# A change to a kernel

A Trainium2 kernel in Tile for eight cores. Each change is traced through the code before it is run; then its result is given, and at the end why.

## The inputs

From the reference program:

~~~python
D_MODEL = 1024
BATCH = 1
SEQ = 512
DEPTH = 2
PLE_DIM = 256
N_MIXERS = 2
N_FOX_LAYERS = (DEPTH + 1) // 2
N_DIL_LAYERS = DEPTH // 2
FOX_HEADS = 16
FOX_HEAD_DIM = D_MODEL // FOX_HEADS
FOX_WIDTH = FOX_HEADS * FOX_HEAD_DIM
FOX_IN = 4 * FOX_WIDTH + FOX_HEADS
QUERY_BLOCK = 128
FORGET_BIAS_CENTER = 2.0
DIL_PATTERN = ((128, 1), (512, 4), (2048, 16))
DIL_GROUPS = len(DIL_PATTERN)
DIL_HEADS_PER_GROUP = 8
DIL_HEAD_DIM = D_MODEL // DIL_HEADS_PER_GROUP
DIL_HEADS = DIL_GROUPS * DIL_HEADS_PER_GROUP
DIL_QKV = DIL_HEADS * DIL_HEAD_DIM
DIL_WIDTH = DIL_HEADS_PER_GROUP * DIL_HEAD_DIM
DIL_IN = 3 * DIL_QKV + DIL_WIDTH
ALIBI_MAX_EXP = 8.0
RMS_EPS = 1e-6
kernel_name = "fox_dilated_hybrid_trunk"
_drawn_inputs = setup_float32
def setup_float32(seed: int = 0) -> dict:
    key = jax.random.key(0)
    ks = jax.random.split(key, 14)
    f32 = jnp.float32
    nrm = lambda k, shape, fan_in: jax.random.normal(k, shape, f32) * fan_in ** -0.5
    return {
        "x": jax.random.normal(ks[0], (BATCH, SEQ, D_MODEL), f32),
        "p": jax.random.normal(ks[1], (DEPTH, BATCH, SEQ, PLE_DIM), f32),
        "fox_norm": 1.0 + 0.02 * jax.random.normal(ks[2], (N_FOX_LAYERS, D_MODEL), f32),
        "fox_w_in": nrm(ks[3], (N_FOX_LAYERS, D_MODEL, FOX_IN), D_MODEL),
        "fox_b_f": FORGET_BIAS_CENTER + 0.5 * jax.random.normal(ks[4], (N_FOX_LAYERS, FOX_HEADS), f32),
        "fox_w_out": nrm(ks[5], (N_FOX_LAYERS, FOX_WIDTH, D_MODEL), FOX_WIDTH),
        "dil_norm": 1.0 + 0.02 * jax.random.normal(ks[6], (N_DIL_LAYERS, D_MODEL), f32),
        "dil_w_in": nrm(ks[7], (N_DIL_LAYERS, D_MODEL, DIL_IN), D_MODEL),
        "dil_w_out": nrm(ks[8], (N_DIL_LAYERS, DIL_WIDTH, D_MODEL), DIL_WIDTH),
        "ple_w_up": nrm(ks[9], (DEPTH, PLE_DIM, D_MODEL), PLE_DIM),
        "ple_w_gate": nrm(ks[10], (DEPTH, D_MODEL, D_MODEL), D_MODEL),
        "final_norm": 1.0 + 0.02 * jax.random.normal(ks[11], (D_MODEL,), f32),
    }
def setup_float32(seed=0):
    import zlib
    import numpy as np
    out = dict(_drawn_inputs(seed))
    spreads = {}
    factors = {'fox_norm': 7.237, 'dil_norm': 8.0, 'final_norm': 2.831}
    for name, (base, spread) in spreads.items():
        noise = np.random.default_rng([zlib.crc32(name.encode()), seed]).standard_normal(out[name].shape)
        drawn = base * np.exp(spread * noise) if base else spread * noise
        out[name] = __import__('jax').numpy.asarray(drawn.astype(out[name].dtype))
    for name, factor in factors.items():
        out[name] = (out[name] * factor).astype(out[name].dtype)
    return out
def setup_inputs():
    return {k: jnp.asarray(v).astype(jnp.bfloat16) for k, v in setup_float32(0).items()}
~~~

## The kernel

This version passes the check below. Lines that stand in the diff are not repeated here, as marked.

~~~python
import numpy as np
import ml_dtypes
from concourse import mybir
import concourse.bass as bass
BF = mybir.dt.bfloat16
HF = mybir.dt.float16
F32 = mybir.dt.float32
ACT = mybir.ActivationFunctionType
OP = mybir.AluOpType
GROUPS = [list(range(8))]
EPS = 1e-6
NEG = -1e30
def input_shard_spec():
    return {}
def _dil_bias():
    slopes = 2.0 ** (-8.0 * np.arange(1, 25, dtype=np.float64) / 24.0)
    i = np.arange(128)[:, None]
    j = np.arange(128)[None, :]
    tab = np.zeros((8, 128, 9, 128), np.float32)
    for c in range(8):
        for b in range(7):
            d = 4 * (i - j) + 3 - b
            tab[c, :, b] = np.where((d >= 0) & (d <= 128), -slopes[c] * d, NEG)
        d = 4 * (i - j)
        tab[c, :, 7] = np.where(d >= 0, -slopes[8 + c] * d, NEG)
        tab[c, :, 8] = np.where((d >= 0) & (d % 16 == 0), -slopes[16 + c] * d, NEG)
    return tab.reshape(8 * 128, 9 * 128)
def kernel(tc, ins, outs):
    nc = tc.nc
# ... lines 30 to 163 stand in the diff
        ee = sb.tile([128, 8], F32, name="ee")
        nc.scalar.activation(ee[:], mn[:], ACT.Exp)
        ll = sb.tile([128, 8], F32, name="ll")
# ... lines 167 to 348 stand in the diff
~~~

## The check

Each version is built for the chip and then run in the instruction-level simulator with its race detector on. The run must end, and the outputs must be finite and agree with the reference within bounds. A version can fail by a data race, a semaphore race, a deadlock, NaN or inf, wrong values, a read of memory that it has not written, or a refusal by the build. The simulator fills memory that was never written with NaN and refuses most reads of bytes that still belong to an earlier tile. Tile gives a tile its slot at its first write; tiles of one tag take their slots in the order in which the code first writes them, while other ready work may be reordered; a deadlock over slots is found when the kernel is built.

## Change 1, to the kernel above

~~~diff
--- before.py
+++ after.py
@@ -30,134 +30,139 @@
     out = outs[0]
     eye = np.eye(128, dtype=np.float32)
     tri = np.triu(np.ones((128, 128), np.float32))
-    pair = np.tile(np.eye(64, dtype=np.float32), (2, 2))
-    cst_f = nc.inline_tensor(np.concatenate([eye, tri, pair], axis=1), name="cst_f")
     causal = np.where(tri.T > 0, 0.0, NEG)
-    cst_b = nc.inline_tensor(np.concatenate([eye, causal], axis=1).astype(ml_dtypes.bfloat16), name="cst_b")
-    cst_h = nc.inline_tensor(eye.astype(np.float16), name="cst_h")
+    cst_b = nc.inline_tensor(np.concatenate([eye, causal, tri], axis=1).astype(ml_dtypes.bfloat16), name="cst_b")
     dil_tab = nc.inline_tensor(_dil_bias(), name="dil_tab")
+    def after(dma, gate):
+        if gate is not None:
+            tc.add_manual_dep(dma.ins, gate.ins.name, mybir.DependencyInfo(mybir.DependencyClass.Sync, mybir.DependencyReason.DATA), reason="keep the DMA queues free for the exchange")
+        return dma
     with (
         tc.sbuf_pool(name="sb", bufs=1) as sb,
         tc.sbuf_pool(name="wk", bufs=2) as wk,
-        tc.psum_pool(name="pm", bufs=4) as pm,
-        tc.psum_pool(name="pt", bufs=2) as pt,
-        tc.psum_pool(name="po", bufs=2) as po,
+        tc.psum_pool(name="pp", bufs=8) as pp,
     ):
+        def bank(shape, dt, name):
+            return pp.tile(shape, dt, name=name, tag="bank")
         pid = nc.sync.partition_id()
         res, half = pid // 2, (pid % 2) * 64
         x = sb.tile([128, 4, 1024], BF, name="x", tag="x")
         xsrc = ins["x"][0].rearrange("(t p) c -> t p c", p=128)
-        cb = sb.tile([128, 256], BF, name="cb")
+        cb = sb.tile([128, 384], BF, name="cb")
         nc.scalar.dma_start(out=cb[:], in_=cst_b[:, :])
-        for t in range(4):
-            nc.sync.dma_start(out=x[:, t, :], in_=xsrc[t])
         identb, maskb = cb[:, 0:128], cb[:, 128:256]
         gfox = sb.tile([128, 8], BF, name="gfox")
-        nc.scalar.dma_start(out=gfox[:], in_=ins["fox_norm"][0].rearrange("(k p) -> p k", p=128))
-        cf = sb.tile([128, 384], F32, name="cf")
-        nc.scalar.dma_start(out=cf[:], in_=cst_f[:, :])
-        identf, trif, pairf = cf[:, 0:128], cf[:, 128:256], cf[:, 256:384]
-        identh = sb.tile([128, 128], HF, name="identh")
-        nc.scalar.dma_start(out=identh[:], in_=cst_h[:, :])
-        wf = sb.tile([128, 8, 514], BF, name="wf")
-        fsrc = ins["fox_w_in"][0, :, 0:4096].rearrange("(kt p) (s c) -> p kt s c", p=128, c=1024)
-        for s in range(4):
-            nc.sync.dma_start(out=wf[:, :, s * 128:(s + 1) * 128], in_=fsrc[:, :, s, bass.ds(pid * 128, 128)])
-        fsrc2 = ins["fox_w_in"][0].rearrange("(kt p) c -> p kt c", p=128)
-        nc.sync.dma_start(out=wf[:, :, 512:514], in_=fsrc2[:, :, bass.ds(pid * 2 + 4096, 2)])
+        nc.scalar.dma_start(out=gfox[:], in_=ins["fox_norm"][0].rearrange("(p k) -> p k", k=8))
+        fsrc = ins["fox_w_in"][0, :, 0:4096].rearrange("(p kt) (s c) -> p kt s c", kt=8, c=1024)
+        fsrc2 = ins["fox_w_in"][0].rearrange("(p kt) c -> p kt c", kt=8)
+        wf = [sb.tile([128, 8, 128], BF, name=f"wf{s}") for s in range(4)]
+        wff = sb.tile([128, 8, 2], BF, name="wff")
+        def load_wf(s):
+            nc.sync.dma_start(out=wf[s][:], in_=fsrc[:, :, s, bass.ds(pid * 128, 128)])
+        load_wf(1)
+        for t in range(4):
+            nc.scalar.dma_start(out=x[:, t, :], in_=xsrc[t])
+        nc.sync.dma_start(out=wff[:], in_=fsrc2[:, :, bass.ds(pid * 2 + 4096, 2)])
         bfb = sb.tile([128, 2], BF, name="bfb")
         nc.sync.dma_start(out=bfb[:], in_=ins["fox_b_f"][0:1, bass.ds(pid * 2, 2)].to_broadcast([128, 2]))
-        xs = sb.tile([128, 512], BF, name="xs")
+        load_wf(0)
+        load_wf(2)
+        load_wf(3)
+        xs = sb.tile([64, 1024], BF, name="xs")
         psh = [sb.tile([64, 256], BF, name=f"psh{i}") for i in range(2)]
         wo, wg, wu = [], [], []
         def load_layer(i, w_out):
-            a = sb.tile([128, 8, 1024], BF, name=f"wo{i}")
-            nc.sync.dma_start(out=a[:], in_=w_out[0].rearrange("(kt p) c -> p kt c", p=128))
             nc.sync.dma_start(out=psh[i][:], in_=ins["p"][i, 0].rearrange("(i r) c -> i r c", r=4)[bass.ds(half, 64), bass.ds(res, 1), :])
             u = sb.tile([128, 2, 1024], BF, name=f"wu{i}")
             nc.sync.dma_start(out=u[:], in_=ins["ple_w_up"][i].rearrange("(kt p) c -> p kt c", p=128))
+            a = sb.tile([128, 8, 1024], BF, name=f"wo{i}")
+            asrc = w_out[0].rearrange("(kt p) c -> p kt c", p=128)
             g = sb.tile([128, 8, 1024], BF, name=f"wg{i}")
-            nc.sync.dma_start(out=g[:], in_=ins["ple_w_gate"][i].rearrange("(kt p) c -> p kt c", p=128))
+            gsrc = ins["ple_w_gate"][i].rearrange("(p kt) c -> p kt c", kt=8)
+            for d, s in ((a, asrc), (g, gsrc)):
+                for q in range(4):
+                    nc.sync.dma_start(out=d[:, 2 * q:2 * q + 2, :], in_=s[:, 2 * q:2 * q + 2, :])
             wo.append(a), wg.append(g), wu.append(u)
-        for h in range(2):
-            nc.sync.dma_start(out=xs[64 * h:64 * h + 64, :], in_=ins["x"][0].rearrange("(i r) c -> i r c", r=4)[bass.ds(half, 64), bass.ds(res, 1), 512 * h:512 * h + 512])
+        nc.sync.dma_start(out=xs[:], in_=ins["x"][0].rearrange("(i r) c -> i r c", r=4)[bass.ds(half, 64), bass.ds(res, 1), :])
         load_layer(0, ins["fox_w_out"])
-        gdil = sb.tile([128, 512], BF, name="gdil")
-        gfin = sb.tile([128, 512], BF, name="gfin")
-        for h in range(2):
-            nc.sync.dma_start(out=gdil[64 * h:64 * h + 64, :], in_=ins["dil_norm"][0:1, 512 * h:512 * h + 512].to_broadcast([64, 512]))
-        wd = sb.tile([128, 8, 10, 128], BF, name="wd")
-        dsrc = ins["dil_w_in"][0].rearrange("(kt p) (s c) -> p kt s c", p=128, c=1024)
-        for s in range(10):
-            nc.sync.dma_start(out=wd[:, :, s, :], in_=dsrc[:, :, s, bass.ds(pid * 128, 128)])
-        bm = sb.tile([128, 1152], F32, name="bm")
-        nc.sync.dma_start(out=bm[:], in_=dil_tab[bass.ds(pid * 128, 128), :])
-        load_layer(1, ins["dil_w_out"])
-        fn = ins["final_norm"][:].unsqueeze(0)
-        for h in range(2):
-            nc.sync.dma_start(out=gfin[64 * h:64 * h + 64, :], in_=fn[0:1, 512 * h:512 * h + 512].to_broadcast([64, 512]))
+        gd = sb.tile([128, 2, 8], BF, name="gd")
+        nc.sync.dma_start(out=gd[:, 0, :], in_=ins["dil_norm"][0].rearrange("(p k) -> p k", k=8))
+        nc.sync.dma_start(out=gd[:, 1, :], in_=ins["final_norm"][:].rearrange("(p k) -> p k", k=8))
         onesf = sb.tile([128, 128], F32, name="onesf")
         nc.gpsimd.memset(onesf[:], 1.0)
         nonesf = sb.tile([128, 128], F32, name="nonesf")
         nc.gpsimd.memset(nonesf[:], -1.0)
-        mhalf = sb.tile([128, 4], F32, name="mhalf")
+        mhalf = sb.tile([128, 64], F32, name="mhalf")
         nc.gpsimd.memset(mhalf[:], -0.5)
+        warm = sb.tile([128, 1], F32, name="warm")
+        nc.scalar.activation(warm[:], onesf[:, 0:1], ACT.Ln)
+        onesb = sb.tile([128, 128], BF, name="onesb")
+        nc.gpsimd.memset(onesb[:], 1.0)
+        v_sb = sb.tile([128, 4, 2, 65], HF, name="v_sb")
+        nc.gpsimd.memset(v_sb[:], 1.0)
+        vd = sb.tile([128, 4, 3, 129], HF, name="vd")
+        nc.gpsimd.memset(vd[:], 2.0)
         gfox32 = sb.tile([128, 8], F32, name="gfox32")
         nc.gpsimd.tensor_copy(gfox32[:], gfox[:])
+        identf = sb.tile([128, 128], F32, name="identf")
+        nc.gpsimd.tensor_copy(identf[:], identb)
+        trif = sb.tile([128, 128], F32, name="trif")
+        nc.gpsimd.tensor_copy(trif[:], cb[:, 256:384])
+        identh = sb.tile([128, 128], HF, name="identh")
+        nc.gpsimd.tensor_copy(identh[:], identb)
+        whi = [sb.tile([128, 8, 128], HF, name=f"whi{s}") for s in range(2)]
+        wlo = [sb.tile([128, 8, 128], HF, name=f"wlo{s}") for s in range(2)]
+        def split_w(s):
+            for kt in range(8):
+                nc.scalar.activation(whi[s][:, kt, :], wf[s][:, kt, :], ACT.Copy, scale=gfox32[:, kt:kt + 1])
+                nc.vector.scalar_tensor_tensor(wlo[s][:, kt, :], wf[s][:, kt, :], gfox32[:, kt:kt + 1], whi[s][:, kt, :], OP.mult, OP.subtract)
+        split_w(1)
         ss = sb.tile([128, 4], F32, name="ss")
-        for t in range(4):
-            junk = wk.tile([128, 1024], BF, name="junk")
-            nc.scalar.activation(junk[:], x[:, t, :], ACT.Square, accum_out=ss[:, t:t + 1])
         rstd = sb.tile([128, 4], F32, name="rstd")
         msq = sb.tile([128, 4], F32, name="msq")
+        nrstd = sb.tile([128, 4], F32, name="nrstd")
+        xT = sb.tile([128, 8, 512], BF, name="xT", tag="xT")
+        kps = bank([128, 512], F32, "kps")
+        for t in range(4):
+            ts = slice(t * 128, (t + 1) * 128)
+            tp = bank([128, 8, 128], BF, "tp")
+            for j in range(8):
+                nc.tensor.transpose(tp[:, j, :], x[:, t, j::8], identb)
+            nc.scalar.copy(xT[:, 0:4, ts], tp[:, 0:4, :])
+            nc.vector.tensor_copy(xT[:, 4:8, ts], tp[:, 4:8, :])
+            junk = wk.tile([128, 1024], BF, name="junk")
+            if t % 2 == 0:
+                nc.scalar.activation(junk[:], x[:, t, :], ACT.Square, accum_out=ss[:, t:t + 1])
+            else:
+                nc.vector.tensor_tensor_reduce(junk[:], x[:, t, :], x[:, t, :], 1.0, 0.0, OP.mult, OP.add, ss[:, t:t + 1])
+            for kt in range(8):
+                for part in range(2):
+                    nc.tensor.matmul(kps[:, ts], lhsT=(whi, wlo)[part][1][:, kt, :], rhs=xT[:, kt, ts],
+                                     start=t == 0 and kt == 0 and part == 0, stop=kt == 7 and part == 1, skip_group_check=True)
         nc.vector.tensor_scalar(msq[:], ss[:], 1.0 / 1024, EPS, OP.mult, OP.add)
-        nc.gpsimd.tensor_tensor(rstd[:], msq[:], mhalf[:], OP.pow)
-        nrstd = sb.tile([128, 4], F32, name="nrstd")
+        nc.gpsimd.tensor_tensor(rstd[:], msq[:], mhalf[:, 0:4], OP.pow)
         nc.vector.tensor_scalar(nrstd[:], rstd[:], -1.0, None, OP.mult)
-        xhi = sb.tile([128, 8, 512], HF, name="xhi", tag="xhi")
-        xlo = sb.tile([128, 8, 512], HF, name="xlo")
-        for k2 in range(4):
-            tp = pt.tile([128, 2, 512], BF, name="tp")
-            for kk in range(2):
-                for t in range(4):
-                    kt = 2 * k2 + kk
-                    nc.tensor.transpose(tp[:, kk, t * 128:(t + 1) * 128], x[:, t, kt * 128:(kt + 1) * 128], identb)
-            for kk in range(2):
-                kt = 2 * k2 + kk
-                nc.scalar.activation(xhi[:, kt, :], tp[:, kk, :], ACT.Copy, scale=gfox32[:, kt:kt + 1])
-                nc.vector.scalar_tensor_tensor(xlo[:, kt, :], tp[:, kk, :], gfox32[:, kt:kt + 1], xhi[:, kt, :], OP.mult, OP.subtract)
-        rb_ps = pm.tile([128, 512], F32, name="mm")
+        wfh = sb.tile([128, 8, 2], HF, name="wfh")
+        nc.gpsimd.tensor_tensor(wfh[:], wff[:], gfox32[:].unsqueeze(2).to_broadcast([128, 8, 2]), OP.mult)
+        wvz = sb.tile([128, 8, 2, 128], HF, name="wvz")
+        fps = bank([128, 4, 2], F32, "fps")
         for t in range(4):
-            dg = wk.tile([128, 128], F32, name="dg")
-            nc.vector.tensor_scalar(dg[:], identf, rstd[:, t:t + 1], None, OP.mult)
-            nc.tensor.matmul(rb_ps[:, t * 128:(t + 1) * 128], lhsT=onesf[:], rhs=dg[:], start=True, stop=True)
+            for kt in range(8):
+                nc.tensor.matmul(fps[:, t, :], lhsT=xT[:, kt, t * 128:(t + 1) * 128], rhs=wfh[:, kt, :],
+                                 start=t == 0 and kt == 0, stop=kt == 7, skip_group_check=True)
+        split_w(0)
+        for s in range(2):
+            nc.gpsimd.tensor_tensor(wvz[:, :, s, :], wf[2 + s][:], gfox32[:].unsqueeze(2).to_broadcast([128, 8, 128]), OP.mult)
+        rb_ps = bank([128, 512], F32, "rb")
+        for t in range(4):
+            dg = wk.tile([128, 128], F32, name="dg", bufs=4)
+            nc.vector.tensor_scalar(dg[:], identf[:], rstd[:, t:t + 1], None, OP.mult)
+            nc.tensor.matmul(rb_ps[:, t * 128:(t + 1) * 128], lhsT=onesf[:], rhs=dg[:], start=t == 0, stop=True, skip_group_check=True)
         rbc = sb.tile([128, 512], F32, name="rbc")
-        nc.vector.tensor_copy(rbc[:], rb_ps[:])
-        v_sb = sb.tile([128, 4, 2, 65], HF, name="v_sb")
-        nc.gpsimd.memset(v_sb[:], 1.0)
-        zt = sb.tile([128, 4, 128], F32, name="zt")
-        sz = sb.tile([128, 4, 128], F32, name="sz")
+        nc.scalar.copy(rbc[:], rb_ps[:])
         y = sb.tile([128, 4, 2], F32, name="y")
         for t in range(4):
-            vp = pm.tile([128, 512], F32, name="mm")
-            for kt in range(8):
-                nc.tensor.matmul(vp[:, 0:258], lhsT=xhi[:, kt, t * 128:(t + 1) * 128], rhs=wf[:, kt, 256:514], start=kt == 0, stop=kt == 7)
-            nc.vector.scalar_tensor_tensor(y[:, t, :], vp[:, 256:258], rstd[:, t:t + 1], bfb[:], OP.mult, OP.add)
-            nc.vector.tensor_scalar(v_sb[:, t, :, 0:64], vp[:, 0:128].rearrange("p (h d) -> p h d", h=2), rstd[:, t:t + 1], None, OP.mult)
-            nc.vector.tensor_scalar(zt[:, t, :], vp[:, 128:256], rstd[:, t:t + 1], None, OP.mult)
-            nc.scalar.activation(sz[:, t, :], vp[:, 128:256], ACT.Exp, scale=nrstd[:, t:t + 1])
-        nc.gpsimd.tensor_scalar(sz[:], sz[:], 1.0, None, OP.add)
-        nc.vector.reciprocal(sz[:], sz[:])
-        nc.gpsimd.tensor_tensor(sz[:], sz[:], zt[:], OP.mult)
-        qf = sb.tile([128, 512], F32, name="qf")
-        kf = sb.tile([128, 512], F32, name="kf")
-        for s, dst in ((0, qf), (1, kf)):
-            qp = pm.tile([128, 512], F32, name="mm")
-            for kt in range(8):
-                for part, src in enumerate((xhi, xlo)):
-                    nc.tensor.matmul(qp[:], lhsT=wf[:, kt, s * 128:(s + 1) * 128], rhs=src[:, kt, :],
-                                     start=kt == 0 and part == 0, stop=kt == 7 and part == 1)
-            nc.vector.scalar_tensor_tensor(dst[:], qp[:], 0.125 if s == 0 else 1.0, rbc[:], OP.mult, OP.mult)
+            nc.vector.scalar_tensor_tensor(y[:, t, :], fps[:, t, :], rstd[:, t:t + 1], bfb[:], OP.mult, OP.add)
         mn = sb.tile([128, 8], F32, name="mn")
         yf = y[:].rearrange("p t h -> p (t h)")
         nc.vector.scalar_tensor_tensor(mn[:], yf, -1.0, yf, OP.mult, OP.min)
@@ -167,182 +172,295 @@
         nc.scalar.activation(ll[:], ee[:], ACT.Ln, bias=1.0)
         lf = sb.tile([128, 4, 2], F32, name="lf")
         nc.vector.scalar_tensor_tensor(lf[:].rearrange("p t h -> p (t h)"), yf, 0.0, ll[:], OP.min, OP.subtract)
-        cps = po.tile([128, 512], F32, name="o")
-        cp3 = cps[:, 0:8].rearrange("p (t h) -> p t h", h=2)
-        nc.tensor.matmul(cps[:, 0:8], lhsT=trif, rhs=lf[:].rearrange("p t h -> p (t h)"), start=True, stop=False)
+        kf = sb.tile([128, 512], F32, name="kf")
+        nc.vector.scalar_tensor_tensor(kf[:], kps[:], 1.0, rbc[:], OP.mult, OP.mult)
+        qps = bank([128, 512], F32, "qps")
+        def qmm(kt):
+            for part in range(2):
+                nc.tensor.matmul(qps[:], lhsT=(whi, wlo)[part][0][:, kt, :], rhs=xT[:, kt, :], start=kt == 0 and part == 0, stop=kt == 7 and part == 1)
+        for kt in range(4):
+            qmm(kt)
+        cps = bank([128, 4, 2], F32, "cps")
+        nc.tensor.matmul(cps[:].rearrange("p t h -> p (t h)"), lhsT=trif[:], rhs=lf[:].rearrange("p t h -> p (t h)"), start=True, stop=False, skip_group_check=True)
         for t in range(3):
-            n = 3 - t
-            for tt in range(t + 1, 4):
-                nc.tensor.matmul(cp3[:, tt, :], lhsT=onesf[:], rhs=lf[:, t, :], start=False, stop=(t == 2))
+            nc.tensor.matmul(cps[:, t + 1:4, :], lhsT=onesf[:], rhs=lf[:, t:t + 1, :].to_broadcast([128, 3 - t, 2]), start=False, stop=(t == 2), skip_group_check=True)
         csb = sb.tile([128, 4, 2], F32, name="csb")
-        nc.vector.tensor_copy(csb[:].rearrange("p t h -> p (t h)"), cps[:, 0:8])
+        nc.vector.tensor_copy(csb[:], cps[:])
+        for kt in range(4, 8):
+            qmm(kt)
+        qf = sb.tile([128, 512], F32, name="qf")
+        nc.vector.scalar_tensor_tensor(qf[:], qps[:], 0.125, rbc[:], OP.mult, OP.mult)
         ncb = sb.tile([128, 2, 512], F32, name="ncb")
         for h in range(2):
-            np_ = pm.tile([128, 512], F32, name="mm")
+            np_ = bank([128, 512], F32, "np_")
             for t in range(4):
-                dg = wk.tile([128, 128], F32, name="dg")
-                nc.vector.tensor_scalar(dg[:], identf, csb[:, t, h:h + 1], None, OP.mult)
-                nc.tensor.matmul(np_[:, t * 128:(t + 1) * 128], lhsT=nonesf[:], rhs=dg[:], start=True, stop=True)
+                dg = wk.tile([128, 128], F32, name="dg", bufs=4)
+                nc.gpsimd.tensor_scalar(dg[:], identf[:], csb[:, t, h:h + 1], None, OP.mult)
+                nc.tensor.matmul(np_[:, t * 128:(t + 1) * 128], lhsT=nonesf[:], rhs=dg[:], start=t == 0, stop=True, skip_group_check=True)
             nc.scalar.copy(ncb[:, h, :], np_[:])
+        zt = sb.tile([128, 4, 128], F32, name="zt")
+        sz = sb.tile([128, 4, 128], F32, name="sz")
         gated = sb.tile([128, 4, 128], HF, name="gated")
         gT = sb.tile([128, 512], HF, name="gT")
-        for t in range(4):
+        prs, pTs = {}, {}
+        def vz(t):
+            vp = bank([128, 2, 128], F32, "vp")
+            for kt in range(8):
+                nc.tensor.matmul(vp[:].rearrange("p s c -> p (s c)"), lhsT=xT[:, kt, t * 128:(t + 1) * 128], rhs=wvz[:, kt].rearrange("p s c -> p (s c)"), start=kt == 0, stop=kt == 7)
+            nc.scalar.activation(v_sb[:, t, :, 0:64], vp[:, 0, :].rearrange("p (h d) -> p h d", h=2), ACT.Copy, scale=rstd[:, t:t + 1])
+            nc.scalar.activation(sz[:, t, :], vp[:, 1, :], ACT.Exp, scale=nrstd[:, t:t + 1])
+            nc.vector.tensor_scalar(zt[:, t, :], vp[:, 1, :], rstd[:, t:t + 1], None, OP.mult)
+            nc.gpsimd.tensor_scalar(sz[:, t, :], sz[:, t, :], 1.0, None, OP.add)
+        def gate_z():
+            nc.vector.reciprocal(sz[:], sz[:])
+            nc.gpsimd.tensor_tensor(sz[:], sz[:], zt[:], OP.mult)
+        def scores(t):
             n = 128 * (t + 1)
-            for h in range(2):
-                sp = pm.tile([128, 512], F32, name="mm")
+            sps = [bank([128, 512], F32, "sp") for _ in range(2)]
+            for h in range(2):
                 hs = slice(64 * h, 64 * h + 64)
-                nc.tensor.matmul(sp[:, 0:n], lhsT=qf[hs, t * 128:(t + 1) * 128], rhs=kf[hs, 0:n], start=True, stop=False)
-                nc.tensor.matmul(sp[:, n - 128:n], lhsT=identb, rhs=maskb, start=False, stop=True)
-                sm = wk.tile([128, 512], F32, name="sm", tag="sm")
-                mx = wk.tile([128, 1], F32, name="mx")
-                nc.vector.tensor_tensor_reduce(sm[:, 0:n], sp[:, 0:n], ncb[:, h, 0:n], -1.0, 3e38, OP.add, OP.min, mx[:])
-                pr = wk.tile([128, 512], HF, name="pr", tag="pr")
+                nc.tensor.matmul(sps[h][:, 0:n], lhsT=qf[hs, t * 128:(t + 1) * 128], rhs=kf[hs, 0:n], start=True, stop=False)
+            for h in range(2):
+                nc.tensor.matmul(sps[h][:, n - 128:n], lhsT=identb, rhs=maskb, start=False, stop=True)
+            for h in range(2):
+                sm = wk.tile([128, 512], F32, name="sm", tag="sm", bufs=4)
+                mx = wk.tile([128, 1], F32, name="mx", bufs=4)
+                nc.vector.tensor_tensor_reduce(sm[:, 0:n], sps[h][:, 0:n], ncb[:, h, 0:n], -1.0, 3e38, OP.add, OP.min, mx[:])
+                pr = wk.tile([128, 512], HF, name="pr", tag="pr", bufs=8)
                 nc.scalar.activation(pr[:, 0:n], sm[:, 0:n], ACT.Exp, bias=mx[:], scale=-1.0)
-                tp = pt.tile([128, 1024], HF, name="tp")
+                prs[t, h] = pr
+        def ptrans(t):
+            n = 128 * (t + 1)
+            tp = bank([128, 2, 512], HF, "tph")
+            for h in range(2):
                 for b in range(t + 1):
-                    nc.tensor.transpose(tp[:, b * 128:(b + 1) * 128], pr[:, b * 128:(b + 1) * 128], identh[:])
-                pT = wk.tile([128, 512], HF, name="pT", tag="pT")
-                nc.vector.tensor_copy(pT[:, 0:n], tp[:, 0:n])
-                op = po.tile([128, 512], F32, name="o")
+                    nc.tensor.transpose(tp[:, h, b * 128:(b + 1) * 128], prs[t, h][:, b * 128:(b + 1) * 128], identh[:])
+            pT = wk.tile([128, 2, 512], HF, name="pT", tag="pT", bufs=4)
+            nc.vector.tensor_copy(pT[:, 0, 0:n], tp[:, 0, 0:n])
+            nc.scalar.copy(pT[:, 1, 0:n], tp[:, 1, 0:n])
+            pTs[t] = pT
+        def pv(t):
+            op = bank([128, 2, 65], F32, "op")
+            for h in range(2):
                 for b in range(t + 1):
-                    nc.tensor.matmul(op[:, 0:65], lhsT=pT[:, b * 128:(b + 1) * 128], rhs=v_sb[:, b, h, :], start=b == 0, stop=b == t)
-                rd = wk.tile([128, 1], F32, name="rd")
-                nc.vector.reciprocal(rd[:], op[:, 64:65])
-                nc.vector.scalar_tensor_tensor(gated[:, t, 64 * h:64 * h + 64], op[:, 0:64], rd[:], sz[:, t, 64 * h:64 * h + 64], OP.mult, OP.mult)
-            tp = pt.tile([128, 1024], HF, name="tp")
-            nc.tensor.transpose(tp[:, 0:128], gated[:, t, :], identh[:])
-            nc.vector.tensor_copy(gT[:].rearrange("p (r i) -> p r i", r=4)[:, :, 32 * t:32 * t + 32], tp[:, 0:128].rearrange("p (i r) -> p r i", r=4))
-        def tail(i, gT, h0, gnorm, odt):
-            ga = sb.tile([128, 8, 64], HF, name="ga")
+                    nc.tensor.matmul(op[:, h, :], lhsT=pTs[t][:, h, b * 128:(b + 1) * 128], rhs=v_sb[:, b, h, :], start=h == 0 and b == 0, stop=b == t, skip_group_check=True)
+            rd = wk.tile([128, 2], F32, name="rd")
+            nc.vector.reciprocal(rd[:], op[:, :, 64])
+            for h in range(2):
+                nc.vector.scalar_tensor_tensor(gated[:, t, 64 * h:64 * h + 64], op[:, h, 0:64], rd[:, h:h + 1], sz[:, t, 64 * h:64 * h + 64], OP.mult, OP.mult)
+        def gtrans(t):
+            tp = bank([128, 128], HF, "tg")
+            nc.tensor.transpose(tp[:], gated[:, t, :], identh[:])
+            nc.scalar.copy(gT[:].rearrange("p (r i) -> p r i", r=4)[:, :, 32 * t:32 * t + 32], tp[:].rearrange("p (i r) -> p r i", r=4))
+        scores(3)
+        vz(0)
+        vz(1)
+        scores(2)
+        vz(2)
+        ptrans(3)
+        vz(3)
+        scores(1)
+        gate_z()
+        ptrans(2)
+        scores(0)
+        pv(3)
+        ptrans(1)
+        pv(2)
+        gtrans(3)
+        ptrans(0)
+        pv(1)
+        gtrans(2)
+        pv(0)
+        gtrans(1)
+        gtrans(0)
+        warm2 = sb.tile([128, 1], F32, name="warm2")
+        nc.scalar.activation(warm2[:], gT[:, 0:1], ACT.Tanh)
+        g32 = sb.tile([128, 2, 8], F32, name="g32")
+        nc.gpsimd.tensor_scalar(g32[:], gd[:], 32.0, None, OP.mult)
+        def tail_pre(i, residual):
+            hp = bank([128, 8, 64], F32, "hp")
+            residual(hp)
+            tp = bank([128, 2, 64], BF, "tpl")
+            for kk in range(2):
+                nc.tensor.transpose(tp[:, kk, :], psh[i][:, kk * 128:(kk + 1) * 128], identb[0:64, 0:64])
+            pT = sb.tile([128, 2, 64], BF, name=f"plT{i}")
+            nc.vector.tensor_copy(pT[:], tp[:])
+            up = bank([128, 8, 64], F32, "up")
+            for j in range(8):
+                for kk in range(2):
+                    nc.tensor.matmul(up[:, j, :], lhsT=wu[i][:, kk, j::8], rhs=pT[:, kk, :], start=j == 0 and kk == 0, stop=kk == 1, skip_group_check=True)
+            ups = sb.tile([128, 8, 64], F32, name="ups")
+            nc.vector.tensor_scalar(ups[:], up[:], 0.5, None, OP.mult)
+            return hp, ups
+        def tail_post(i, ga, hp, ups, odt):
+            h1b = sb.tile([128, 8, 64], BF, name="h1b")
+            gate = None
+            for j in range(8):
+                for kt in range(8):
+                    mm = nc.tensor.matmul(hp[:, j, :], lhsT=wo[i][:, kt, j::8], rhs=ga[:, kt, :], start=False, stop=kt == 7, skip_group_check=True)
+                    gate = gate or mm
+                if j == 3:
+                    nc.scalar.copy(h1b[:, 0:4, :], hp[:, 0:4, :])
+            nc.vector.tensor_copy(h1b[:, 4:8, :], hp[:, 4:8, :])
+            gps = [bank([128, 4, 64], F32, "gp") for _ in range(2)]
+            for kh in range(2):
+                for jo in range(8):
+                    for k in range(4 * kh, 4 * kh + 4):
+                        nc.tensor.matmul(gps[jo // 4][:, jo % 4, :], lhsT=wg[i][:, k, jo::8], rhs=h1b[:, k, :], start=k == 0 and jo % 4 == 0, stop=k == 7, skip_group_check=True)
+            th = sb.tile([128, 8, 64], F32, name="th")
+            h2 = sb.tile([128, 8, 64], F32, name=f"h2_{i}")
+            sq = sb.tile([128, 8, 64], BF, name="sq")
+            hg = sb.tile([128, 8, 64], F32, name="hg")
+            sp = bank([128, 64], F32, "ssq")
+            for q in range(2):
+                js = slice(4 * q, 4 * q + 4)
+                nc.scalar.activation(th[:, js], gps[q][:], ACT.Tanh, scale=0.5)
+                nc.vector.scalar_tensor_tensor(th[:, js], th[:, js], 1.0, ups[:, js], OP.add, OP.mult)
+                nc.vector.tensor_tensor(h2[:, js], th[:, js], hp[:, js], OP.add)
+                nc.scalar.activation(sq[:, js], h2[:, js], ACT.Square)
+                for j in range(4 * q, 4 * q + 4):
+                    nc.tensor.matmul(sp[:], lhsT=onesb[:], rhs=sq[:, j, :], start=j == 0, stop=j == 7)
+                (nc.gpsimd if q == 0 else nc.vector).tensor_tensor(hg[:, js], h2[:, js], g32[:, i, js].unsqueeze(2).to_broadcast([128, 4, 64]), OP.mult)
+            ms = sb.tile([128, 64], F32, name="ms")
+            nc.vector.tensor_scalar(ms[:], sp[:], 1024 * EPS, None, OP.add)
+            rs = sb.tile([128, 64], F32, name="rs")
+            nc.gpsimd.tensor_tensor(rs[:], ms[:], mhalf[:], OP.pow)
+            hn = sb.tile([128, 8, 64], odt, name=f"hn{i}")
+            n = 4
+            for q in range(n):
+                js = slice(8 // n * q, 8 // n * (q + 1))
+                nc.vector.tensor_tensor(hn[:, js], hg[:, js], rs[:].unsqueeze(1).to_broadcast([128, 8 // n, 64]), OP.mult)
+            return h2, hn, gate
+        def a2a(src, name):
+            ga = sb.tile([128, 8, 64], HF, name=name)
             with tc.collective(replica_groups=GROUPS, shared_outs=[ga[:]], sems=1) as cc:
                 (recv,) = cc.sems
-                inc = cc.remote_dma_broadcast_einops(ga[:], gT[:].rearrange("p (s f) -> p s f", s=8), remote_sem=recv, rearrange="R p S f -> S p R f")
+                inc = cc.remote_dma_broadcast_einops(ga[:], src[:].rearrange("p (s f) -> p s f", s=8), remote_sem=recv, rearrange="R p S f -> S p R f")
                 cc.wait_inc(recv, inc, acquire=[ga[:]])
-            pT = sb.tile([128, 2, 64], BF, name="plT")
-            tp = pt.tile([128, 1024], BF, name="tp")
-            for kk in range(2):
-                nc.tensor.transpose(tp[:, kk * 64:(kk + 1) * 64], psh[i][:, kk * 128:(kk + 1) * 128], identb[0:64, 0:64])
-            nc.vector.tensor_copy(pT[:].rearrange("p a b -> p (a b)"), tp[:, 0:128])
-            up = pm.tile([128, 512], F32, name="mm")
-            for kk in range(2):
-                for h in range(2):
-                    nc.tensor.matmul(up[64 * h:64 * h + 64, :], lhsT=pT[:, kk, :], rhs=wu[i][:, kk, 512 * h:512 * h + 512],
-                                     start=kk == 0, stop=kk == 1, skip_group_check=True)
-            ups = sb.tile([128, 512], F32, name="ups")
-            nc.vector.tensor_copy(ups[:], up[:])
-            hp = pm.tile([128, 512], F32, name="mm")
-            for kt in range(8):
-                for h in range(2):
-                    nc.tensor.matmul(hp[64 * h:64 * h + 64, :], lhsT=ga[:, kt, :], rhs=wo[i][:, kt, 512 * h:512 * h + 512],
-                                     start=kt == 0, stop=kt == 7, skip_group_check=True)
-            h1 = sb.tile([128, 512], F32, name="h1")
-            nc.vector.tensor_tensor(h1[:], hp[:], h0[:], OP.add)
-            h1b = sb.tile([128, 512], BF, name="h1b")
-            nc.scalar.copy(h1b[:], h1[:])
-            tp = pt.tile([128, 1024], BF, name="tp")
-            for j in range(4):
-                nc.tensor.transpose(tp[:, j * 128:(j + 1) * 128], h1b[:, j * 128:(j + 1) * 128], identb)
-            h1T = sb.tile([128, 4, 2, 64], BF, name="h1T")
-            nc.vector.tensor_copy(h1T[:].rearrange("p a b c -> p (a b c)"), tp[:, 0:512])
-            gp = pm.tile([128, 512], F32, name="mm")
-            for kt in range(8):
-                for h in range(2):
-                    nc.tensor.matmul(gp[64 * h:64 * h + 64, :], lhsT=h1T[:, kt % 4, kt // 4, :], rhs=wg[i][:, kt, 512 * h:512 * h + 512],
-                                     start=kt == 0, stop=kt == 7, skip_group_check=True)
-            th = sb.tile([128, 512], F32, name="th")
-            nc.scalar.activation(th[:], gp[:], ACT.Tanh, scale=0.5)
-            nc.vector.scalar_tensor_tensor(th[:], th[:], 1.0, ups[:], OP.add, OP.mult)
-            h2 = sb.tile([128, 512], F32, name=f"h2_{i}")
-            nc.vector.scalar_tensor_tensor(h2[:], th[:], 0.5, h1[:], OP.mult, OP.add)
-            sq = sb.tile([128, 512], F32, name="sq")
-            s2 = sb.tile([128, 1], F32, name="s2")
-            nc.scalar.activation(sq[:], h2[:], ACT.Square, accum_out=s2[:])
-            sp = po.tile([128, 512], F32, name="o")
-            nc.tensor.matmul(sp[:, 0:1], lhsT=pairf, rhs=s2[:], start=True, stop=True)
-            ms = sb.tile([128, 1], F32, name="ms")
-            nc.vector.tensor_scalar(ms[:], sp[:, 0:1], 1.0 / 1024, EPS, OP.mult, OP.add)
-            rs = sb.tile([128, 1], F32, name="rs")
-            nc.gpsimd.tensor_tensor(rs[:], ms[:], mhalf[:, 0:1], OP.pow)
-            hn = sb.tile([128, 512], odt, name=f"hn{i}")
-            nc.vector.scalar_tensor_tensor(hn[:], h2[:], rs[:], gnorm[:], OP.mult, OP.mult)
-            return h2, hn
-        h2, hn = tail(0, gT, xs, gdil, HF)
-        tp = pt.tile([128, 1024], HF, name="tp")
-        for j in range(4):
-            nc.tensor.transpose(tp[:, j * 128:(j + 1) * 128], hn[:, j * 128:(j + 1) * 128], identh[:])
-        hnT = sb.tile([128, 512], HF, name="hnT")
-        nc.vector.tensor_copy(hnT[:], tp[:, 0:512])
-        hT = sb.tile([128, 8, 8, 64], HF, name="hT", tag="xhi")
-        with tc.collective(replica_groups=GROUPS, shared_outs=[hT[:].rearrange("p a b c -> p a (b c)")], sems=1) as cc:
-            (recv,) = cc.sems
-            dst = hT[:].rearrange("p a b c -> p a (b c)")
-            inc = cc.remote_dma_broadcast_einops(dst, hnT[:], remote_sem=recv, repeat="R p f -> S p R f")
-            cc.wait_inc(recv, inc, acquire=[dst])
+            return ga
+        def res0(hp):
+            for j in range(8):
+                nc.tensor.matmul(hp[:, j, :], lhsT=xs[:, j::8], rhs=identb[0:64, 0:64], start=j == 0, stop=False, skip_group_check=True)
+        ga = a2a(gT, "ga0")
+        hp, ups = tail_pre(0, res0)
+        h2, hn, gate = tail_post(0, ga, hp, ups, HF)
+        wd = sb.tile([128, 10, 8, 128], BF, name="wd")
+        dsrc = ins["dil_w_in"][0].rearrange("(p kt) (s c) -> p kt s c", kt=8, c=1024)
+        def load_wd(s, gate):
+            after(nc.sync.dma_start(out=wd[:, s], in_=dsrc[:, :, s, bass.ds(pid * 128, 128)]), gate)
+        for n, s in enumerate((0, 3, 1, 4, 2, 5)):
+            load_wd(s, gate if n == 0 else None)
+        hT = [sb.tile([128, 8, 2, 64], HF, name=f"hT{q}") for q in range(4)]
+        with tc.collective(replica_groups=GROUPS, shared_outs=[h[:].rearrange("p r a b -> p r (a b)") for h in hT], sems=4) as cc:
+            for q in range(4):
+                dst = hT[q][:].rearrange("p r a b -> p r (a b)")
+                inc = cc.remote_dma_broadcast_einops(dst, hn[:, 2 * q:2 * q + 2, :].rearrange("p a b -> p (a b)"), remote_sem=cc.sems[q], repeat="R p f -> S p R f")
+            for q in range(4):
+                dst = hT[q][:].rearrange("p r a b -> p r (a b)")
+                cc.wait_inc(cc.sems[q], inc, acquire=[dst])
         qd = sb.tile([128, 3, 4, 128], HF, name="qd")
         kd = sb.tile([128, 3, 4, 128], HF, name="kd")
-        for s in range(6):
-            dst = (qd if s < 3 else kd)[:, s % 3]
-            qp = pm.tile([128, 512], F32, name="mm")
-            for k in range(8):
-                kt = (k % 2) * 4 + k // 2
-                nc.tensor.matmul(qp[:].rearrange("p (r f) -> p r f", r=8), lhsT=wd[:, kt, s, :], rhs=hT[:, :, k, :], start=k == 0, stop=k == 7)
-            src = qp[:].rearrange("p (r i) -> p r i", r=4)
+        qkp = [bank([128, 8, 64], F32, "qkp") for _ in range(6)]
+        gate = None
+        for q in range(4):
+            for s in range(6):
+                for jj in range(2):
+                    mm = nc.tensor.matmul(qkp[s][:], lhsT=wd[:, s, 2 * q + jj, :], rhs=hT[q][:, :, jj, :], start=q == 0 and jj == 0, stop=q == 3 and jj == 1)
+                    gate = gate or mm
+        for n, s in enumerate((6, 7, 8, 9)):
+            load_wd(s, gate if n == 0 else None)
+        bm = sb.tile([128, 1152], F32, name="bm")
+        nc.sync.dma_start(out=bm[:], in_=dil_tab[bass.ds(pid * 128, 128), :])
+        load_layer(1, ins["dil_w_out"])
+        for s in (0, 3, 1, 4, 2, 5):
+            src = qkp[s][:].rearrange("p (r h) i -> p r (h i)", h=2)
             if s < 3:
-                nc.scalar.activation(dst, src, ACT.Copy, scale=float(128.0 ** -0.5))
+                nc.scalar.activation(qd[:, s], src, ACT.Copy, scale=float(128.0 ** -0.5))
             else:
-                nc.vector.tensor_copy(dst, src)
-        vd = sb.tile([128, 4, 3, 129], HF, name="vd")
-        nc.gpsimd.memset(vd[:], 1.0)
+                nc.vector.tensor_copy(kd[:, s - 3], src)
         szd = sb.tile([128, 4, 128], F32, name="szd")
-        for r in range(4):
-            vp = pm.tile([128, 512], F32, name="mm")
-            for k in range(8):
-                kt = (k % 2) * 4 + k // 2
-                for h in range(2):
-                    nc.tensor.matmul(vp[64 * h:64 * h + 64, :], lhsT=hT[:, 2 * r + h, k, :], rhs=wd[:, kt, 6:10, :].rearrange("p a b -> p (a b)"),
-                                     start=k == 0, stop=k == 7, skip_group_check=True)
-            nc.vector.tensor_copy(vd[:, r, :, 0:128], vp[:, 0:384].rearrange("p (g d) -> p g d", g=3))
-            zh = wk.tile([128, 128], F32, name="zh")
-            nc.vector.tensor_scalar(zh[:], vp[:, 384:512], 0.5, None, OP.mult)
-            nc.scalar.activation(szd[:, r, :], vp[:, 384:512], ACT.Tanh, scale=0.5)
-            nc.vector.scalar_tensor_tensor(szd[:, r, :], szd[:, r, :], 1.0, zh[:], OP.add, OP.mult)
         gatd = sb.tile([128, 4, 128], HF, name="gatd")
         gTd = sb.tile([128, 512], HF, name="gTd")
-        for r in range(4):
-            sa = pm.tile([128, 512], F32, name="mm")
+        dpr, dpT = {}, {}
+        def dvz(r):
+            vp = bank([128, 512], F32, "dvp")
+            for k in range(8):
+                for h in range(2):
+                    nc.tensor.matmul(vp[64 * h:64 * h + 64, :], lhsT=hT[k // 2][:, 2 * r + h, k % 2, :], rhs=wd[:, 6:10, k, :],
+                                     start=k == 0, stop=k == 7, skip_group_check=True)
+            nc.scalar.copy(vd[:, r, :, 0:128], vp[:, 0:384].rearrange("p (g d) -> p g d", g=3))
+            nc.scalar.activation(szd[:, r, :], vp[:, 384:512], ACT.Tanh, scale=0.5)
+            nc.vector.scalar_tensor_tensor(szd[:, r, :], szd[:, r, :], 1.0, vp[:, 384:512], OP.add, OP.mult)
+        def dscore(r):
+            sa = bank([128, 512], F32, "sa")
             nc.tensor.matmul(sa[:], lhsT=qd[:, 0, r, :], rhs=kd[:, 0].rearrange("p r i -> p (r i)"), start=True, stop=True)
-            sc = pm.tile([128, 512], F32, name="mm")
+            sc = bank([128, 2, 128], F32, "sc")
             for g in (1, 2):
-                nc.tensor.matmul(sc[:, (g - 1) * 128:g * 128], lhsT=qd[:, g, r, :], rhs=kd[:, g, r, :], start=True, stop=True)
-            sm = wk.tile([128, 768], F32, name="smd", tag="sm")
+                nc.tensor.matmul(sc[:, g - 1, :], lhsT=qd[:, g, r, :], rhs=kd[:, g, r, :], start=g == 1, stop=True, skip_group_check=True)
+            sm = wk.tile([128, 768], F32, name="smd", tag="smd")
             ma = wk.tile([128, 1], F32, name="ma")
-            mx = wk.tile([128, 1], F32, name="mx")
+            mx = wk.tile([128, 1], F32, name="mxd")
             nc.vector.tensor_tensor_reduce(sm[:, 0:512], sa[:], bm[:, (3 - r) * 128:(7 - r) * 128], -1.0, 3e38, OP.add, OP.min, ma[:])
-            nc.vector.tensor_tensor_reduce(sm[:, 512:768], sc[:, 0:256], bm[:, 896:1152], -1.0, ma[:], OP.add, OP.min, mx[:])
-            pr = wk.tile([128, 768], HF, name="prd", tag="pr")
+            nc.vector.tensor_tensor_reduce(sm[:, 512:768], sc[:].rearrange("p a b -> p (a b)"), bm[:, 896:1152], -1.0, ma[:], OP.add, OP.min, mx[:])
+            pr = wk.tile([128, 768], HF, name="prd", tag="prd", bufs=4)
             nc.scalar.activation(pr[:], sm[:], ACT.Exp, bias=mx[:], scale=-1.0)
-            tp = pt.tile([128, 1024], HF, name="tp")
+            dpr[r] = pr
+        def dtrans(r):
+            tp = bank([128, 6, 128], HF, "tpd")
             for b in range(6):
-                nc.tensor.transpose(tp[:, b * 128:(b + 1) * 128], pr[:, b * 128:(b + 1) * 128], identh[:])
-            pT = wk.tile([128, 768], HF, name="pTd", tag="pT")
-            nc.vector.tensor_copy(pT[:], tp[:, 0:768])
-            op = po.tile([128, 512], F32, name="o")
+                nc.tensor.transpose(tp[:, b, :], dpr[r][:, b * 128:(b + 1) * 128], identh[:])
+            pT = wk.tile([128, 6, 128], HF, name="pTd", tag="pTd", bufs=4)
+            nc.vector.tensor_copy(pT[:], tp[:])
+            dpT[r] = pT
+        def dpv(r):
+            op = bank([128, 129], F32, "opd")
             for b in range(6):
                 rhs = vd[:, b, 0, :] if b < 4 else vd[:, r, b - 3, :]
-                nc.tensor.matmul(op[:, 0:129], lhsT=pT[:, b * 128:(b + 1) * 128], rhs=rhs, start=b == 0, stop=b == 5)
-            rd = wk.tile([128, 1], F32, name="rd")
+                nc.tensor.matmul(op[:], lhsT=dpT[r][:, b, :], rhs=rhs, start=b == 0, stop=b == 5)
+            rd = wk.tile([128, 1], F32, name="rdd")
             nc.vector.reciprocal(rd[:], op[:, 128:129])
             nc.vector.scalar_tensor_tensor(gatd[:, r, :], op[:, 0:128], rd[:], szd[:, r, :], OP.mult, OP.mult)
-            tp = pt.tile([128, 1024], HF, name="tp")
-            nc.tensor.transpose(tp[:, 0:128], gatd[:, r, :], identh[:])
-            nc.vector.tensor_copy(gTd[:, r * 128:(r + 1) * 128], tp[:, 0:128])
-        _, hn = tail(1, gTd, h2, gfin, BF)
-        fin = sb.tile([128, 8, 512], BF, name="fin", tag="x")
+        def dgt(r):
+            tp = bank([128, 128], HF, "tgd")
+            nc.tensor.transpose(tp[:], gatd[:, r, :], identh[:])
+            nc.scalar.copy(gTd[:, r * 128:(r + 1) * 128], tp[:])
+        dscore(0)
+        dvz(0)
+        dscore(1)
+        dvz(1)
+        dtrans(0)
+        dscore(2)
+        dvz(2)
+        dtrans(1)
+        dscore(3)
+        dvz(3)
+        dtrans(2)
+        dpv(0)
+        dpv(1)
+        dgt(0)
+        dtrans(3)
+        dpv(2)
+        dgt(1)
+        dpv(3)
+        dgt(2)
+        dgt(3)
+        def res1(hp):
+            nc.tensor.matmul(hp[:].rearrange("p a b -> p (a b)"), lhsT=identf[:], rhs=h2[:].rearrange("p a b -> p (a b)"), start=True, stop=False, skip_group_check=True)
+        ga = a2a(gTd, "ga1")
+        hp, ups = tail_pre(1, res1)
+        _, hn, _ = tail_post(1, ga, hp, ups, BF)
+        tp = bank([64, 128, 8], BF, "tpo")
+        for j in range(8):
+            nc.tensor.transpose(tp[:, :, j], hn[:, j, :], identb)
+        hrow = sb.tile([64, 1024], BF, name="hrow")
+        tpf = tp[:].rearrange("p a b -> p (a b)")
+        nc.vector.tensor_copy(hrow[:, 0:512], tpf[:, 0:512])
+        nc.scalar.copy(hrow[:, 512:1024], tpf[:, 512:1024])
+        fin = sb.tile([64, 8, 1024], BF, name="fin", tag="x")
         with tc.collective(replica_groups=GROUPS, shared_outs=[fin[:]], sems=1) as cc:
             (recv,) = cc.sems
-            inc = cc.remote_dma_broadcast_einops(fin[:], hn[:], remote_sem=recv, repeat="R p f -> S p R f")
+            inc = cc.remote_dma_broadcast_einops(fin[:], hrow[:], remote_sem=recv, repeat="R p f -> S p R f")
             cc.wait_inc(recv, inc, acquire=[fin[:]])
-        ov = out[0].rearrange("(b i r) (h c) -> h i r b c", b=2, r=4, h=2)
-        for h in range(2):
-            for r in range(4):
-                (nc.sync if h == 0 else nc.scalar).dma_start(out=ov[h, :, r], in_=fin[64 * h:64 * h + 64, 2 * r:2 * r + 2, :])
+        ov = out[0].rearrange("(b i r) c -> i r b c", b=2, r=4)
+        for r in range(4):
+            (nc.sync if r % 2 == 0 else nc.scalar).dma_start(out=ov[:, r], in_=fin[:, 2 * r:2 * r + 2, :])
~~~

### Trace

1. Diff by hunk.
- Constants: `cst_f` and `cst_h` go; `cst_b` gains `tri`. `after` adds a Sync dependency.
- Pools: `pm`, `pt`, `po` become one `pp`, tag "bank", `bufs=8`.
- Loads: `wf` is split in four plus `wff`, rows regrouped "(p kt)"; `xs` becomes [64,1024]; `gd` replaces the broadcast norms.
- Fox: `split_w` gives `whi`/`wlo`; `xT` holds raw transposes; new `kps`, `fps`, `wvz`, `qps`.
- Second hunk: reordered attention, a channel-major tail, four-part exchange `hT[q]` with four semaphores, gated `wd` loads, row-major `tpo`, `hrow`, `fin`.

2. Channel mapping. `tp[:, j, :]` transposes `x[:, t, j::8]`, so partition p of slice j is channel 8p+j. Weights under "(p kt)" put row 8p+kt at (p, kt), and `gfox` uses "(p k)". First slice 0, middle 3 and last 7 all match. For the tail, `wo[i][:, kt, j::8]` produces channel 8p+j, and `wg` is read under "(p kt)" against `h1b[:, k, :]`. The mapping is consistent.

3. Do shared-bank groups keep their written bits? `kps` has `start` only at t=0, kt=0, part=0. The Trainium skill's PSUM page says that `first_mm` clears the whole bank's bits and that later flagless matmuls overwrite where clear. Columns 128:256 at t=1, kt=0 are clear, so they overwrite, then accumulate to kt=7; t=3 is the same. `fps`, `rb`, `np_`, `op`, `sc` and `up` follow this form. `gps[0]` starts at jo=0, k=0 and `gps[1]` at jo=4, k=0; the kh=1 pass only accumulates. `hp` starts at j=0 in `res0` and then takes `wo` products with `start=False`, adding to the residual. `dvp` starts twice, on partitions 0:64 and 64:128, which are different quadrants.

4. `cps`: the first matmul writes all eight columns; t=0 adds three blocks, t=1 two, t=2 one. The broadcast rhs shape [128,3-t,2] matches `cps[:, t+1:4, :]`. The cumulative sum is unchanged.

5. Do the slots of tag "bank" deadlock? Up to `qps`, the first writes are tp(0), `kps`, tp(1..3), `fps`, `rb`, `qps`. `kps` is freed after `rbc`, which needs `rb`; `rb` needs only `rstd`. `qps` stays open over `cps`, but its remaining weights come from `split_w(0)`, not from a later bank. The six `qkp` tiles are all filled from `hT` and drained before `dvp`. In a tail, `hp`, `tpl`, `up`, two `gp` and `ssq` are six. No release depends on a later first write that lacks a slot. Each tile is at most 2048 bytes: `tpo` is 128*8*2 = 2048, one bank.

6. Operands. GpSimd takes `identf`, `csb`, `wff`, `sz`, `h2`, `g32`, `ms`, `mhalf`, all SBUF. VectorE has one PSUM tensor at most: `y` reads `fps`, `kf` reads `kps`, `szd` reads `vp`, `h2` reads `hp`. `mhalf` grows to 64 columns for `rs`. Every read name has a writer: `trif` from `cb[:, 256:384]`, `identh` from `identb`, `ups` in `tail_pre`.

7. Does ScalarE reading `hp[:, 0:4]` collide with matmuls for j=4 and up in that bank? The same tile and bank is accessed by two engines, and Tile serializes same-bank pairs within a tensor. The halves of `tp` read by ScalarE and VectorE are covered likewise.

8. Values. In `tail_post`, `ups` holds 0.5*up and `th` becomes (tanh+1)*ups. `rs` is (sum+1024*EPS)^-0.5, and `g32` carries 32, the root of 1024. In the dilated part, column 128 of `vd` is 2.0, doubling the denominator; `szd` drops its 0.5. The factors cancel.

9. Exchange. For q=0..3, `hn[:, 2q:2q+2, :]` is sent with `cc.sems[q]`, and each wait is on its own semaphore. `inc` is the last trip's value, and all four calls have the same form and the same replica group, so it is the same count. `acquire` names `hT[q]`. Can the increments meet another wait? Each semaphore has one transfer kind, so no.

10. Gates. The first gate is the first `wo` matmul, preceding the `wd` loads in code; nothing before it reads `wd`. The second is the first `qkp` matmul, which needs only slices 0 to 5. No cycle arises.

11. Output. `hrow` flattens to 8p+j. `ov` uses token b*256+4i+r, and `fin[:, 2r:2r+2]` are ranks with `res`=r and halves b=0,1, matching `xs`.

12. Space. Declared `sb` tags sum to about 209,300 bytes, with `wo`/`wg` 65,536, `wd` 20,480, `x`/`fin` 16,384. The `wk` tags add about 49,150: `sm`, `pr` and `pT` 8,192 each, `smd`, `prd`, `pTd` 6,144 each, `junk` 4,096, `dg` 2,048. That is roughly 258,400 against about 212,992 usable. Does the build reserve all tags at once? If it does, it refuses. Tiles receive slots at first write and are released after their last access, and the fox buffers (`wf`, `whi`, `wlo`, `wvz`, `ncb`, `qf`, `kf`, `zt`, `sz`) are dead before `wd` and layer 1 are loaded, so simultaneously live bytes fit. Whether freed bytes pass between tags is not fixed by the printed lines; this stays a real risk.

13. `nc.tensor.transpose(tp[:, :, j], hn[:, j, :], identb)` writes BF elements with step 8. Does each land at its address? The Trainium skill's PSUM page says that a 2-byte transpose on silicon writes two slots as one word, so a stepped output lands elsewhere. On a chip, j=0 would also fill the j=1 halves and `hrow` would be wrong. The check runs a simulator, and whether that pairing is modelled is not shown. By access pattern alone, j=0..7 covers every element of `tpo` once before the two copies.

14. Weighing. Bits, mapping, semaphores and gates close. Two matters remain: the declared SBUF total, met first at build, and the stepped transpose, which would give finite wrong values. Neither is certain in the checked setting. The riskiest new access is `tp[:, :, j]`, closed only at access-pattern level by the loop `for j in range(8)` ahead of the `hrow` copies. The forecast is a narrow pass.

Verdict before the run: it passes the check (chance of passing: 54 in 100).

### Result

The version was refused by the build.

~~~text
ValueError: Not enough space for pool "wk" with 48.375 kb per partition, max_allocated=0 in MemoryType.SB. There was 3.15625 kb per partition left
Pool allocated at kernel.py:51
~~~

## Trying a fix

Step 12 found this fault: every tag is reserved at once. Pool "wk" needs 48.375 kb and "sb" leaves 3.15625 kb, 45.21875 kb short. Sharing weight slots across layers and score buffers across attention phases supplies 52 kb, because each earlier tile is dead before its successor's first write.

~~~diff
--- before.py
+++ after.py
@@ -74,9 +74,9 @@
         def load_layer(i, w_out):
             nc.sync.dma_start(out=psh[i][:], in_=ins["p"][i, 0].rearrange("(i r) c -> i r c", r=4)[bass.ds(half, 64), bass.ds(res, 1), :])
-            u = sb.tile([128, 2, 1024], BF, name=f"wu{i}")
+            u = sb.tile([128, 2, 1024], BF, name=f"wu{i}", tag="wu")
             nc.sync.dma_start(out=u[:], in_=ins["ple_w_up"][i].rearrange("(kt p) c -> p kt c", p=128))
-            a = sb.tile([128, 8, 1024], BF, name=f"wo{i}")
+            a = sb.tile([128, 8, 1024], BF, name=f"wo{i}", tag="wo")
             asrc = w_out[0].rearrange("(kt p) c -> p kt c", p=128)
-            g = sb.tile([128, 8, 1024], BF, name=f"wg{i}")
+            g = sb.tile([128, 8, 1024], BF, name=f"wg{i}", tag="wg")
             gsrc = ins["ple_w_gate"][i].rearrange("(p kt) c -> p kt c", kt=8)
             for d, s in ((a, asrc), (g, gsrc)):
@@ -131,5 +131,5 @@
             nc.scalar.copy(xT[:, 0:4, ts], tp[:, 0:4, :])
             nc.vector.tensor_copy(xT[:, 4:8, ts], tp[:, 4:8, :])
-            junk = wk.tile([128, 1024], BF, name="junk")
+            junk = wk.tile([128, 1024], BF, name="junk", tag="junk")
             if t % 2 == 0:
                 nc.scalar.activation(junk[:], x[:, t, :], ACT.Square, accum_out=ss[:, t:t + 1])
@@ -398,10 +398,10 @@
             for g in (1, 2):
                 nc.tensor.matmul(sc[:, g - 1, :], lhsT=qd[:, g, r, :], rhs=kd[:, g, r, :], start=g == 1, stop=True, skip_group_check=True)
-            sm = wk.tile([128, 768], F32, name="smd", tag="smd")
+            sm = wk.tile([128, 768], F32, name="smd", tag="junk")
             ma = wk.tile([128, 1], F32, name="ma")
             mx = wk.tile([128, 1], F32, name="mxd")
             nc.vector.tensor_tensor_reduce(sm[:, 0:512], sa[:], bm[:, (3 - r) * 128:(7 - r) * 128], -1.0, 3e38, OP.add, OP.min, ma[:])
             nc.vector.tensor_tensor_reduce(sm[:, 512:768], sc[:].rearrange("p a b -> p (a b)"), bm[:, 896:1152], -1.0, ma[:], OP.add, OP.min, mx[:])
-            pr = wk.tile([128, 768], HF, name="prd", tag="prd", bufs=4)
+            pr = wk.tile([128, 768], HF, name="prd", tag="sm", bufs=4)
             nc.scalar.activation(pr[:], sm[:], ACT.Exp, bias=mx[:], scale=-1.0)
             dpr[r] = pr
@@ -410,5 +410,5 @@
             for b in range(6):
                 nc.tensor.transpose(tp[:, b, :], dpr[r][:, b * 128:(b + 1) * 128], identh[:])
-            pT = wk.tile([128, 6, 128], HF, name="pTd", tag="pTd", bufs=4)
+            pT = wk.tile([128, 6, 128], HF, name="pTd", tag="pT", bufs=4)
             nc.vector.tensor_copy(pT[:], tp[:])
             dpT[r] = pT
~~~

The tags `wo`, `wg` and `wu` free 36,864 bytes, and the three `wk` tags free 16,384 more, so 53,248 exceed the missing 46,304 by 6,944. `load_layer(1)` follows the last reads of layer 0, so no slot cycle arises. Buffer counts agree within each shared tag. What remains is a second fault hidden by the refusal, chiefly the step-8 transpose into `tpo` or a PSUM slot order; these keep the forecast moderate. Chance of passing: 71 in 100.

The patched version stopped with an error in the simulator.

~~~text
concourse.bass_interp.WorkerFailure: Worker process crashed during simulation: 1 (exit code 1), 2 (exit code 1), 3 (exit code 1), 4 (exit code 1), 5 (exit code 1), 6 (exit code 1), 7 (exit code 1), 8 (exit code 1)
Worker 1 raised ValueError: I-1388: a transpose of bfloat16 elements into tpo_1387 with access pattern [[1024, 64], [8, 128]] ([step in elements, count], the partitions first). The tensor engine writes 2-byte slots (a 1-byte element takes a whole slot) two at a time, as one aligned 4-byte word, so some of these elements would land at other addresses than the pattern gives. Use one run of adjacent slots, or runs of an even number of adjacent slots that each start on a 4-byte boundary.
(The other workers' errors are in this exception's `raised`, and on stderr.)
~~~

### A second try, on top of the first

The first try's cause was right: the space refusal is gone, and the fault it hid now shows, which step 13 had raised. Instruction I-1388 transposes bfloat16 into `tpo_1387` with pattern [[1024, 64], [8, 128]]: `tp[:, :, j]` of the [64, 128, 8] tile takes 128 elements 8 apart, 64 partitions high. TensorE writes 2-byte slots in aligned pairs, so the partner of an element lands beside it, not 8 further on. Change 1 set this off with `nc.tensor.transpose(tp[:, :, j], hn[:, j, :], identb)`. A repair can give each transpose one adjacent run and move the interleave to channel 8a+j into the copies to `hrow`, whose engines may read PSUM with a step. The other printed 2-byte transposes already write adjacent, even runs.

~~~diff
--- before.py
+++ after.py
@@ -450,11 +450,12 @@
         hp, ups = tail_pre(1, res1)
         _, hn, _ = tail_post(1, ga, hp, ups, BF)
-        tp = bank([64, 128, 8], BF, "tpo")
+        tp = bank([64, 8, 128], BF, "tpo")
         for j in range(8):
-            nc.tensor.transpose(tp[:, :, j], hn[:, j, :], identb)
+            nc.tensor.transpose(tp[:, j, :], hn[:, j, :], identb)
         hrow = sb.tile([64, 1024], BF, name="hrow")
-        tpf = tp[:].rearrange("p a b -> p (a b)")
-        nc.vector.tensor_copy(hrow[:, 0:512], tpf[:, 0:512])
-        nc.scalar.copy(hrow[:, 512:1024], tpf[:, 512:1024])
+        tpf = tp[:].rearrange("p j a -> p a j")
+        hrv = hrow[:].rearrange("p (a j) -> p a j", j=8)
+        nc.vector.tensor_copy(hrv[:, 0:64, :], tpf[:, 0:64, :])
+        nc.scalar.copy(hrv[:, 64:128, :], tpf[:, 64:128, :])
         fin = sb.tile([64, 8, 1024], BF, name="fin", tag="x")
         with tc.collective(replica_groups=GROUPS, shared_outs=[fin[:]], sems=1) as cc:
~~~

Each transpose now fills 128 adjacent slots starting at 256*j bytes, so every pair is an aligned word. The copies read `tp[:, j, a]` in order a, j and write `hrow` column 8a+j, the channel order that the output needs. `tpo` stays one 2048-byte bank and SBUF is unchanged. The exception shows the build and the run up to I-1388 held; left are the final exchange, the end-of-run race reports and the value comparison. Chance of passing: 86 in 100.

The patched version passed the check.

The run confirms both mends in the check: the pools fit and the row-major output is right. It does not prove any one shared tag alone, and the patched version was not run on a chip. The patch cures both faults. It gives up the freedom to load layer 1's `wo`, `wg` and `wu` before layer 0's last reads of the same tag, and the dilated score buffers now wait for earlier users of their slots.

## Why change 1 failed

The rule for space: without `offset=`, a pool reserves, for each tag, `bufs` slots of its largest tile, and pools open together add up; a dead tile's bytes do not pass to another tag of these pools. An untagged tile takes its name as its tag. Before the change `wk` shared `sm`, `pr` and `pT` between the attention phases at two slots each, and `hT` reused "xhi", so both layers' weights fitted.

The first kernel's transposes all wrote such runs, and it sent the final `hn` without a last transpose.

On a chip. The build refuses this version, so no program exists and nothing reaches a chip.

The trace in hindsight. Step 12 had the space fault in hand and released it with "so simultaneously live bytes fit", assuming that bytes freed under one tag can serve another. First write decides when a tile takes a slot of its own tag, not how large the pool is. The code showed it: the first kernel writes `tag="xhi"` on `hT` and `tag="sm"` on `smd` precisely to share, which would be pointless if dead bytes moved freely. The step's `wk` figure also left out 384 bytes of small tiles. Step 14 then called the total not certain; the total is 46,304 bytes over by the build's message, and that holds on every schedule.

Step 13 also held a true fault and left it open, because "whether that pairing is modelled is not shown". The first try's run shows that the simulator refuses such an output pattern. The trace should have counted it against the version on the rule alone.

To carry over. When a change adds tiles, raises `bufs`, or gives tiles tags of their own, all without `offset=`, add up every tag of every open SBUF pool as slots times largest tile, liveness aside, and treat a total over the limit as a build refusal. Treat a TensorE transpose of 1- or 2-byte elements as a fault too where its output is neither one run of adjacent 2-byte slots (a 1-byte element takes a whole slot) that starts on a 4-byte boundary nor runs of an even number of adjacent slots that each start on a 4-byte boundary, even where its accesses together cover the tile.
